# A change to a kernel

A Trainium2 kernel in raw Bass. Each change is traced through the code before it is run; then its result is given, and at the end why.

## The inputs

From the reference program:

~~~python
D_MODEL = 1024
BATCH = 1
SEQ = 2048
DEPTH = 1
DEC_BATCH = 8
DEC_SEQ = 8
PAST_LEN = 4096
PAGE_SIZE = 128
N_MIXERS = 4
W_GRP = D_MODEL // N_MIXERS
D_IN = 9 * W_GRP
LRU_HEADS = 4
LRU_HD = W_GRP // LRU_HEADS
LRU_CONV = 4
LRU_C = 8.0
SCONV_W = 3
S5_CH = 16
S5_GROUPS = W_GRP // S5_CH
S5_STATE = 64
ATT_HEADS = 4
HEAD_DIM = W_GRP // ATT_HEADS
PATTERNS = ((128, 1), (512, 4), (2048, 16))
MAX_WINDOW = 2048
Q_BLK = 128
REL_BUCKETS = 32
REL_MAX_DIST = 2048
N_GROUPS = 4
EXP_PER_GROUP = 8
N_EXPERTS = N_GROUPS * EXP_PER_GROUP
TOP_K = 2
D_EXPERT = 512
MOE_BLK = 128
EPS = 1e-6
NEG = -1e30
kernel_name = 'hybrid_parallel_groups_decode_step'
~~~

The reference program's inputs, by name, type and shape:

~~~text
x_prompt: float32 [1, 2048, 1024]
x_sample: float32 [8, 8, 1024]
c_prompt: float32 [1, 1024]
c_sample: float32 [8, 1024]
state_lru_h: float32 [1, 8, 256]
state_lru_conv: float32 [1, 8, 3, 256]
state_sconv: float32 [1, 8, 2, 256]
state_s5_re: float32 [1, 8, 16, 64]
state_s5_im: float32 [1, 8, 16, 64]
cache_win_k: float32 [1, 8, 2048, 4, 64]
cache_win_v: float32 [1, 8, 2048, 4, 64]
rel_bias: float32 [32, 4]
mod_w: float32 [1, 1024, 6144]
mod_b: float32 [1, 6144]
norm_mix: float32 [1, 1024]
norm_ffn: float32 [1, 1024]
w_in: float32 [1, 1024, 2304]
lru_conv_w: float32 [1, 4, 256]
lru_conv_b: float32 [1, 256]
lru_wa: float32 [1, 4, 64, 64]
lru_ba: float32 [1, 256]
lru_wx: float32 [1, 4, 64, 64]
lru_bx: float32 [1, 256]
lru_lambda: float32 [1, 256]
sconv_w: float32 [1, 3, 256]
s5_log_dt: float32 [1, 16]
s5_a_re: float32 [1, 16, 64]
s5_a_im: float32 [1, 16, 64]
s5_b_re: float32 [1, 16, 64, 16]
s5_b_im: float32 [1, 16, 64, 16]
s5_c_re: float32 [1, 16, 16, 64]
s5_c_im: float32 [1, 16, 16, 64]
s5_d: float32 [1, 256]
s5_glu_w: float32 [1, 256, 512]
s5_glu_b: float32 [1, 512]
q_norm: float32 [1, 64]
k_norm: float32 [1, 64]
out_norm: float32 [1, 1024]
w_out: float32 [1, 1024, 1024]
router_g_w: float32 [1, 1024, 4]
router_g_b: float32 [1, 4]
router_e_w: float32 [1, 1024, 32]
router_e_b: float32 [1, 32]
moe_w_gate: float32 [1, 32, 1024, 512]
moe_w_up: float32 [1, 32, 1024, 512]
moe_w_down: float32 [1, 32, 512, 1024]
~~~

## The kernel

This version passes the check below. Parts that the changes do not touch are left out, as marked.

~~~python
from contextlib import ExitStack
import numpy as np
import concourse.bass as bass
from concourse import mybir
F32 = mybir.dt.float32
I32 = mybir.dt.int32
ALU = mybir.AluOpType
ACT = mybir.ActivationFunctionType
AX = mybir.AxisListType
P = 128
D = 1024
KT = D // P
TP = 2048
NB, NS = 8, 8
T = TP + NB * NS
W = 256
NT = -(-T // P)
# ... lines 18 to 22 left out
NC = NCP + NB
GH = 8
# ... lines 25 to 35 left out
QB = 128
L1 = 384
# ... lines 38 to 49 stand in the diff
         "ld_x0", "ld_x1", "ld_x2", "ld_x3", "ld_x4", "lru_par", "lru_y", "lru_w", "lru_h", "lru_g", "mixer_done", "modT_mm",
         "modT_ready", "mod_mm", "mod_row", "mx_free0", "mx_free1", "mx_free2", "mx_free3", "mx_free4", "mx_full", "norm1_mm",
         "norm1_sq", "norm1_sqrt", "norm1_var", "norm1_x", "ones_ready", "out_normed", "out_sq", "out_sqrt", "out_var",
         "qk_ready", "qk_sq", "qk_sqrt", "qk_ss", "qkT_ready", "v_free", "v_mm", "s5_ang", "s5_et", "s5_ff", "s5_fin", "s5_g",
         "s5_h", "s5_kern", "s5_step", "s5_trig", "s5_y", "z_free", "z_mm"]
# ... lines 55 to 61 stand in the diff
          "st_out2", "st_out3"]
AGAIN = dict(zip(SECOND, FIRST))
def ring_plan(schedule, tiles):
    base, n = {}, 0
    for step in schedule:
        base[step] = n
        n += 0 if step == ("qkv", 0) else tiles.get(step[0], 0)
    return base
def build(nc, A, O):
    with ExitStack() as ctx:
        sems = {}
        def S(name):
            name = AGAIN.get(name, name)
            if name not in sems:
                sems[name] = ctx.enter_context(nc.semaphore(name))
            return sems[name]
        def linker(eng, name):
            count = [0]
            def link(ins):
                count[0] += 1
                ins.then_inc(S(name), 1)
                eng.wait_ge(S(name), count[0])
            return link
        arena = ctx.enter_context(nc.sbuf_tensor("arena", [P, 53200], F32))
        top = [0]
        def take(n, at=None):
            if at is None:
                at = top[0]
                top[0] += n
            assert at + n <= 53200, (at, n)
            return arena[:, at:at + n]
        bank = [ctx.enter_context(nc.psum_tensor(f"bank{i}", [P, 512], F32)) for i in range(8)]
        ident = take(P)
# ... lines 95 to 106 left out
        s5_at = top[0]
# ... lines 108 to 139 left out
        top[0] = h_at
# ... lines 141 to 163 left out
        top[0] = s5_at
# ... lines 165 to 179 left out
        xsq = take(1024)
        top[0] = s5_at
# ... lines 182 to 187 stand in the diff
        hh = take(512)
        hhT = take(512).rearrange("p (k t) -> p k t", k=4)
        yb = take(2 * 1024).rearrange("p (s d) -> p s d", s=2)
        dest = take(NT * 2).bitcast(I32).rearrange("p (i k) -> p i k", k=2)
        gate = take(NT * 2).rearrange("p (i k) -> p i k", k=2)
# ... lines 193 to 215 stand in the diff
        modw = take(4 * 4096, h_at).rearrange("p (n k m) -> p n k m", n=4, k=KT)
# ... lines 217 to 222 left out
        def dram(name, shape, dt=F32):
            return nc.dram_tensor(name, shape, dt).ap()
# ... lines 225 to 238 left out
        ye_d = dram("ye_d", (NSLOT, D))
        SCHEDULE = [("mod",), ("s5par",), ("norm1",), ("z", 0), ("z", 1), ("z", 2), ("z", 3), ("z", 4),
# ... lines 241 to 247 left out
        TILES = {"A": 10, "s5prep": 4, "s5": 16 + 4 + 1 + 8, "outA": 5, "outB": 5, "outC": 5, "glu": 20, "qkv": 1}
        base = ring_plan(SCHEDULE, TILES)
# ... lines 250 to 267 left out
        def parts(*steps):
            def f(step, i):
                for g, lag in steps:
                    if 0 <= i - lag < NT:
                        g(i - lag)
            return f
        def barrier(eng):
            def f(step, n):
                eng.sem_inc(S("phase"), 1)
                eng.wait_ge(S("phase"), 5 * n)
                if n == 1:
                    if eng is nc.sync:
                        for name in FIRST[:len(SECOND)]:
                            eng.sem_clear(S(name))
                        eng.drain().then_inc(S("cleared"), 1)
                    eng.wait_ge(S("cleared"), 1)
                    eng.sem_inc(S("second_part"), 1)
# ... lines 285 to 314 stand in the diff
            BLOCKS.append((0, n, slice(n * QB, (n + 1) * QB), slice(k0 * QB, (n + 1) * QB), range(k0, n + 1)))
        for r in range(4):
            for n in range(4):
                BLOCKS.append((1, 4 * r + n, slice(r + 4 * QB * n, r + 4 * (QB * (n + 1) - 1) + 1, 4),
                               slice(r, r + 4 * (QB * (n + 1) - 1) + 1, 4), range(4 * r, 4 * r + n + 1)))
# ... lines 320 to 322 left out
        def _(sp):
            def mod(step):
                sp.dma_start(vec, A["vec"]).then_inc(S("ld_vec"), 16)
                sp.dma_start(ident, A["ident"]).then_inc(S("ld_vec"), 16)
# ... lines 327 to 332 left out
                for n in range(12):
                    if n >= 4:
                        sp.wait_ge(S("mod_mm"), n - 3)
                    sp.dma_start(modw[:, n % 4], A["mod_w"][n]).then_inc(S(f"ld_modw{n % 4}"), 16)
            def norm1(step):
                sp.wait_ge(S("mod_mm"), 12)
                for c, (t0, w) in enumerate(CHUNKS):
                    sp.dma_start(hT[:, :, t0:t0 + w], A["xT"][:, :, t0:t0 + w]).then_inc(S(f"ld_x{c}"), 16)
            def z(step, i):
                if i >= 3:
                    sp.wait_ge(S("z_mm"), 5 * (i - 2))
# ... lines 344 to 350 stand in the diff
                if i == 0:
# ... lines 352 to 354 left out
                    sp.dma_start(wqkv, A["w_qkv"]).then_inc(S("ld_qkvw"), 16)
                    sp.dma_start(gain, A["qk_gain"]).then_inc(S("ld_qkvw"), 16)
# ... lines 357 to 362 left out
            def bar(step, n):
                if n == 1:
# ... lines 365 to 371 stand in the diff
                sp.dma_start(rbx[0:33], A["rbx"]).then_inc(S("ld_tab"), 16)
# ... lines 373 to 377 left out
                sp.dma_start(hsel, A["hsel"]).then_inc(S("ld_vn"), 16)
# ... lines 379 to 381 left out
                for h in range(4):
                    row = tab_d[h:h + 1]
# ... lines 384 to 426 left out
            def mrg(i):
# ... lines 428 to 442 left out
                sp.dma_start(xt[0:r, i % 2], A["x"][t0:t0 + r]).then_inc(S(f"ld_xt{i % 2}"), 16)
# ... lines 444 to 448 left out
            def route(step):
                for q in range(2):
                    sp.wait_ge(S(f"st_x1{q}"), 16 * (9 - q))
# ... lines 452 to 472 stand in the diff
                    if q == 0:
                        sp.dma_start(g2r[:, 0], mod_d[0:1, 5 * D:6 * D].broadcast_to([P, D])).then_inc(S("ld_g2"), 16)
                        for b in range(NB):
                            sp.dma_start(g2r[8 * b:8 * b + 8, 1], mod_d[1 + b:2 + b, 5 * D:6 * D].broadcast_to([8, D])).then_inc(S("ld_g2"), 16)
# ... lines 477 to 492 left out
        def _(pool):
# ... lines 494 to 505 left out
            def lru(step, j):
# ... lines 507 to 513 left out
                hh, cc = buf[7 + j], buf[0]
# ... lines 515 to 537 left out
            def s5(step, j):
# ... lines 539 to 547 left out
                yb = buf[7][:, 0:GH * NC].rearrange("p (g n) -> p g n", g=GH)
# ... lines 549 to 560 left out
            def out(step):
                row = {"outA": 0, "outB": 2, "outC": 4}[step[0]]
                pool.wait_ge(S("out_normed"), OUTN[step[0]])
                for j in range(2):
                    pool.dma_start(mix_d[row + j], buf[3 + j][:, 0:T]).then_inc(S("st_mixd"), 16)
# ... lines 566 to 570 left out
            def route(step):
# ... lines 572 to 578 stand in the diff
                pool.sem_inc(S("route_const"), 1)
# ... lines 580 to 587 left out
                pool.dma_start(toks, tok_d.rearrange("(p b) o -> p (b o)", p=P)).then_inc(S("ld_toks"), 16)
                pool.wait_ge(S("ld_toks"), 16)
# ... lines 590 to 610 stand in the diff
                    if q >= 4:
                        pool.wait_ge(S("comb_done"), q - 3)
                    for k in range(2):
                        pool.indirect_dma_start(out=cy[0:r, q % 4, k], out_offset=None, in_=ye_d,
                                                in_offset=bass.IndirectOffsetOnAxis(ap=dest[0:r, q, k:k + 1], axis=0)).then_inc(S(f"ld_cy{q % 4}"), 16)
# ... lines 616 to 618 left out
        def _(act):
# ... lines 620 to 710 left out
            def out(step):
                act.wait_ge(S("mixer_done"), ORD[step])
                for j in range(2):
                    link(act.activation(buf[j][:, 0:T], buf[7 + j][:, 0:T], ACT.Square))
                act.sem_inc(S("out_sq"), 1)
                act.wait_ge(S("out_var"), OUTN[step[0]])
                link(act.activation(buf[2][:, 0:T], buf[2][:, 0:T], ACT.Sqrt))
                act.sem_inc(S("out_sqrt"), 1)
# ... lines 719 to 743 left out
            def bar(step, n):
                if n == 1:
                    for q in range(2):
# ... lines 747 to 753 stand in the diff
                    w = min(512, L1 + L2 + L3 - 512 * c)
                    act.wait_ge(S("tab_mm"), c + 1)
                    link(act.copy(tabs[0:4, 512 * c:512 * c + w], bank[c][0:4, 0:w]))
# ... lines 757 to 783 left out
                    act.sem_inc(S("smp_exp"), 1)
# ... lines 785 to 826 left out
            def route(step):
                act.wait_ge(S("rt_x"), 1)
                link(act.activation(rs[:, 0, :, 0:4], rs[:, 0, :, 0:4], ACT.Exp))
                link(act.activation(rs[:, 1, :, 0], rs[:, 1, :, 0], ACT.Exp))
# ... lines 831 to 871 stand in the diff
        @block.vector
        def _(dve):
            link = linker(dve, "dve_own")
            TT, STT, TS = dve.tensor_tensor, dve.scalar_tensor_tensor, dve.tensor_scalar
            def bc(ap, w):
                return ap.unsqueeze(2).broadcast_to([ap.shape[0], ap.shape[1], w])
            def s5par(step):
                ar, ai, ldt, stp, ex, ang, mag, co, si, abr, abi, zr, zi, m8, t1, t2 = (s5p[:, n] for n in range(16))
                BX, BY, CX, CY = (s5b[:, n] for n in range(4))
# ... lines 881 to 1034 left out
            def s5prep(step, j):
                X, Y, CX, CY = (s5b[:, n, GH * j:GH * j + GH] for n in range(4))
                gs = slice(GH * j, GH * j + GH)
# ... lines 1038 to 1065 left out
            def s5(step, j):
                gs = slice(GH * j, GH * j + GH)
# ... lines 1068 to 1133 left out
            def out(step):
                row = {"outA": 0, "outB": 2, "outC": 4}[step[0]]
                for c, (t0, w) in enumerate(CHUNKS):
                    n = base[step] + c
                    dve.wait_ge(S("mx_full"), n + 1)
                    link(TS(buf[2][:, t0:t0 + w], mx(n)[:, 0:w], 1.0 / W, EPS, ALU.mult, ALU.add))
                    dve.sem_inc(S(f"mx_free{n % RB}"), 1)
                dve.sem_inc(S("out_var"), 1)
                dve.wait_ge(S("out_sqrt"), OUTN[step[0]])
                link(dve.reciprocal(buf[2][:, 0:T], buf[2][:, 0:T]))
                for j in range(2):
                    link(STT(buf[3 + j][:, 0:T], buf[7 + j][:, 0:T], V("out_norm", row + j), buf[2][:, 0:T], ALU.mult, ALU.mult))
                dve.sem_inc(S("out_normed"), 1)
                dve.wait_ge(S("st_mixd"), 32 * OUTN[step[0]])
                dve.sem_inc(S("mixer_done"), 1)
# ... lines 1149 to 1169 left out
            def att(step):
# ... lines 1171 to 1193 left out
                def outs(u):
                    if u % 4 == 3:
                        bk = u // 4
# ... lines 1197 to 1229 left out
                    dve.sem_inc(S("smp_max"), 1)
# ... lines 1231 to 1238 left out
                    dve.sem_inc(S("smp_o"), 1)
# ... lines 1240 to 1290 left out
            def nrm(i):
# ... lines 1292 to 1303 left out
                link(STT(h, x1[0:r, i % 2], ss, g[0:r, 1], ALU.mult, ALU.mult))
                link(TT(h, h, g[0:r, 2], ALU.add))
# ... lines 1306 to 1311 stand in the diff
                link(dve.tensor_copy(blk0, blk_i))
                it4 = io32[:, 0:4].unsqueeze(1).broadcast_to([P, NT, 4])
                it32 = io32.unsqueeze(1).broadcast_to([P, NT, 32])
                m1, m2, gx = rs[:, 2, :, 0], rs[:, 2, :, 1], rs[:, 0, :, 0:4]
# ... lines 1316 to 1332 left out
                dve.sem_inc(S("rt_x"), 1)
# ... lines 1334 to 1336 left out
                dve.sem_inc(S("rt_oh"), 1)
# ... lines 1338 to 1343 left out
                cnt, pad, ends, bs, on = (re_[:, n] for n in range(5))
# ... lines 1345 to 1355 left out
                for k, oh in enumerate((oh1, oh2)):
                    link(TT(t, oh, R, ALU.mult))
                    link(dve.tensor_reduce(slot[:, 0, :, k], t, AX.X, ALU.add))
                flat = slot.rearrange("p n i k -> p n (i k)")
# ... lines 1360 to 1381 stand in the diff
                link(dve.tensor_reduce(gp, gx, AX.X, ALU.add))
                link(dve.reciprocal(gp, gp))
                link(TS(p1, ex, 1.0, None, ALU.add))
                link(dve.reciprocal(p1, p1))
# ... lines 1386 to 1418 stand in the diff
                    r = rows(q)
# ... lines 1420 to 1432 left out
        def _(pe):
            mm = pe.matmul
# ... lines 1435 to 1534 left out
            def out(step):
                pe.wait_ge(S("out_sq"), OUTN[step[0]])
                for c, (t0, w) in enumerate(CHUNKS):
                    n = base[step] + c
                    mx_take(pe, n)
                    for j in range(2):
                        ins = mm(mx(n)[:, 0:w], ones, buf[j][:, t0:t0 + w], start=(j == 0), stop=(j == 1))
                    ins.then_inc(S("mx_full"), 1)
# ... lines 1543 to 1570 left out
            def att(step):
# ... lines 1572 to 1581 left out
                def turn(u):
                    vt = BLOCKS[u // 4][4]
                    pe.wait_ge(S("att_exp"), u + 1)
                    if u >= 2:
                        pe.wait_ge(S("att_ptA" if u % 2 else "att_ptV"), u // 2)
                    for c in range(len(vt)):
                        ins = pe.transpose(bank[2 + u % 2][:, c * P:(c + 1) * P], pp[:, u % 4, c * P:(c + 1) * P], ident)
                    ins.then_inc(S("att_pT"), 1)
                def pv(u):
                    ps, n, q, k, vt = BLOCKS[u // 4]
                    h, bk = u % 4, u // 4
# ... lines 1593 to 1607 left out
            def smp(step):
# ... lines 1609 to 1611 left out
                for hf in range(2):
                    for b4 in range(4):
# ... lines 1614 to 1618 left out
                        for c, (c0, w) in enumerate(((0, 512), (512, 512), (1024, 256))):
                            for hp in range(2):
                                mm(bank[c][rr, 0:w], qb[:, b, hp, :], kc[:, b % 2, hp, c0:c0 + w], start=(hp == 0), stop=(hp == 1),
                                   tile_position=(0, 32 * b4))
# ... lines 1623 to 1638 left out
                    for b4 in range(4):
# ... lines 1640 to 1644 left out
                        mm(bank[6][rr, 0:256], spt[0:8, 10, rr], vn[0:8, b], start=False, stop=True,
                           tile_position=(0, 32 * b4)).then_inc(S("smp_pv"), 1)
# ... lines 1647 to 1676 left out
            def logits(i):
# ... lines 1678 to 1683 left out
                mm(bank[5][0:r, 0:36], ones[0:1, 0:r], rb[0:1, :], start=False, stop=True).then_inc(S("lg_mm"), 1)
            def route(step):
                pe.wait_ge(S("rt_oh"), 1)
                pe.wait_ge(S("route_const"), 1)
                mf = rt[2].rearrange("p i e -> p (i e)")
                mm(bank[0][:, :], tri, mf[:, 0:512], start=True, stop=True)
                mm(bank[1][:, 0:32], tri, mf[:, 512:544], start=True, stop=True)
                mm(bank[2][:, :], ones, mf[:, 0:512], start=True, stop=True)
# ... lines 1692 to 1753 stand in the diff
def _bucket(n):
# ... lines 1755 to 1768 left out
        add = np.where(n > 0, np.log(np.maximum(n, 1)), NEG)
# ... lines 1770 to 1778 left out
def layout(i):
# ... lines 1780 to 1789 left out
    two = lambda v: np.asarray(v)[0].reshape(-1, 2, P).transpose(2, 1, 0).reshape(P, -1)
# ... lines 1791 to 1835 left out
def kernel(**inputs):
# ... lines 1837 to 1840 left out
    A = {n: nc.dram_tensor(n, a.shape, mybir.dt.from_np(a.dtype), kind="ExternalInput").ap() for n, a in arrays.items()}
# ... lines 1842 to 1856 left out
~~~

## The check

Each version is built for the chip and then run in the instruction-level simulator with its race detector on. The run must end, and the outputs must be finite and agree with the reference within bounds. A version can fail by a data race, a semaphore race, a deadlock, NaN or inf, wrong values, a read of memory that it has not written, or a refusal by the build. The simulator fills memory that was never written with NaN and refuses most reads of bytes that still belong to an earlier tile.

## Change 1, to the kernel above

~~~diff
--- before.py
+++ after.py
@@ -38,12 +38,13 @@
 L2 = 640
 L3 = 2064
 GRP, EPG, NE = 4, 8, 32
-MOEB = 256
-NBLK = (2 * T + NE * (MOEB - 1)) // MOEB
-NSUB = 2 * NBLK
-NSLOT = NBLK * MOEB
-LAST = NBLK // 2 - 1
-assert NBLK % 2 == 0
+MOEB = 128
+NPAIR = 66
+NSLOT = NPAIR * MOEB
+LAST = NPAIR // 2 - 1
+HB = 64
+LOW, HIGH = slice(0, HB), slice(HB, P)
+assert NPAIR >= (2 * T + NE * (MOEB - 1)) // MOEB
 DE = 512
 FIRST = ["c_silu", "glu_done", "glu_gelu", "glu_y", "h_ready", "hs_ready", "ld_modw0", "ld_modw1",
          "ld_modw2", "ld_modw3", "ld_qkvw", "ld_s5", "ld_vec", "ld_gatew", "ld_wz0", "ld_wz1", "ld_wz2",
@@ -55,7 +56,7 @@
 SECOND = ["att_exp", "att_max", "att_o", "att_pT", "att_ptA", "att_ptV", "att_pv", "att_s", "comb_done", "dest_ready", "g_mm",
           "h2T_mm", "h2T_ready", "h2_ready", "h2_stored", "hT_mm", "hT_ready", "h_ready2", "lg_free", "lg_mm", "mrg_d",
           "mrg_e", "mrg_o", "mrg_sqrt", "mrg_ss", "odT_mm", "odT_ready", "prj_free", "prj_mm", "qb_ready",
-          "route_const", "route_done", "rt_e", "rt_mm", "rt_oh", "rt_x", "silu", "smp_exp", "smp_max", "smp_o", "smp_pT",
+          "route_const", "route_done", "rt_e", "rt_mm", "rt_oh", "w_first", "rt_x", "silu", "smp_exp", "smp_max", "smp_o", "smp_pT",
           "smp_pt", "smp_pv", "smp_s", "tok_copied", "u_mm", "x1_ready", "x1_sqrt", "x1_ss", "x1_var", "xT_mm", "xtA", "xtV",
           "yA", "yV", "y_mm", "tab_mm", "tab_done",
           "ld_cx0", "ld_cx1", "ld_cx2", "ld_cx3", "ld_g2", "st_out0", "st_out1",
@@ -182,6 +183,7 @@
         wg = take(2 * 4096).rearrange("p (s k n) -> p s k n", s=2, k=KT)
         wu = take(2 * 4096).rearrange("p (s k n) -> p s k n", s=2, k=KT)
         wd = take(2 * 4096).rearrange("p (s k n) -> p s k n", s=2, k=4)
+        xg_at = top[0]
         xg = take(2 * 1024).rearrange("p (s d) -> p s d", s=2)
         xgT = take(2 * 1024).rearrange("p (s k t) -> p s k t", s=2, k=KT)
         gs = take(512)
@@ -193,23 +195,23 @@
         tdst = take(NT * 2).bitcast(I32).rearrange("p (i k) -> p i k", k=2)
         slot = take(3 * NT * 2).rearrange("p (n i k) -> p n i k", n=3, k=2)
         tids = take(NT).bitcast(I32)
-        toks = take(NSUB).bitcast(I32)
+        toks = take(NPAIR).bitcast(I32)
         tokc = take(2).bitcast(I32)
-        bexp = take(NBLK).bitcast(I32)
-        used = take(NSUB).bitcast(I32)
-        zero_i = take(NSUB).bitcast(I32)
+        used, two, par, wland = (take(NPAIR).bitcast(I32) for _ in range(4))
+        wfree = take(NE).bitcast(I32)
+        zero_i = take(NPAIR).bitcast(I32)
         rt = [take(NT * 32).rearrange("p (i e) -> p i e", i=NT) for _ in range(6)]
         rs = take(NT * 8 * 3).rearrange("p (n i e) -> p n i e", n=3, i=NT)
         re_ = take(32 * 6).rearrange("p (n e) -> p n e", n=6)
         io32 = take(32)
         tri = take(P)
-        blk0 = take(NSUB)
-        zsum = take(NSUB)
+        blk0 = take(NPAIR)
+        zsum = take(4 * NPAIR).rearrange("p (n b) -> p n b", n=4)
         assert top[0] <= 53200, top[0]
         io_i = rs.rearrange("p n i e -> p (n i e)")[:, 0:32].bitcast(I32)
-        blk_i = rs.rearrange("p n i e -> p (n i e)")[:, 32:32 + NSUB].bitcast(I32)
-        cmpb = take(NSUB * 32, s5_at).rearrange("p (b e) -> p b e", b=NSUB)
-        cmpc = take(NSUB * 32, s5_at + NSUB * 32).rearrange("p (b e) -> p b e", b=NSUB)
+        blk_i = rs.rearrange("p n i e -> p (n i e)")[:, 32:32 + NPAIR].bitcast(I32)
+        cmpb = take(NPAIR * 32, xg_at).rearrange("p (b e) -> p b e", b=NPAIR)
+        cmpc = take(NPAIR * 32, xg_at + NPAIR * 32).rearrange("p (b e) -> p b e", b=NPAIR)
         cy = take(4 * 2048, s5_at).rearrange("p (s k d) -> p s k d", s=4, k=2)
         cx = take(4 * 1024, s5_at + 8192).rearrange("p (s d) -> p s d", s=4)
         g2r = take(2048, s5_at + 8192 + 4096).rearrange("p (n d) -> p n d", n=2)
@@ -285,30 +287,21 @@
             return f
         def rows(i):
             return min(P, T - i * P)
-        def flag(eng, b):
-            return eng.value_load(used[0:1, bass.ds(b, 1)], min_val=0, max_val=1)
-        def if_used(eng, u, work, signals):
-            if u is None:
-                work()
-                return
-            with eng.If(u > 0):
-                work()
-            with eng.Else():
-                for name, before, n in signals:
-                    if not (isinstance(before, int) and before == 0):
-                        eng.wait_ge(S(name), before)
-                    eng.sem_inc(S(name), n)
-        def quads(eng, sub, signals):
-            for q in range(4):
-                sub(0, q, None if q == 0 or eng is nc.gpsimd else flag(eng, q))
+        def entry(eng, row, n, lo=0, hi=1):
+            return eng.value_load(row[0:1, bass.ds(n, 1)], min_val=lo, max_val=hi)
+        def skipped(eng, signals):
+            for name, before, n in signals:
+                eng.wait_ge(S(name), before)
+                eng.sem_inc(S(name), n)
+        def groups(eng, body, signals):
+            body(0)
             with eng.Fori(1, LAST) as it:
-                four(eng, it, sub, signals)
-            four(eng, LAST, sub, signals)
-        def four(eng, it, sub, signals):
-            def work():
-                for q in range(4):
-                    sub(it, q, None if q == 0 or eng is nc.gpsimd else flag(eng, it * 4 + q))
-            if_used(eng, flag(eng, it * 4), work, signals(it))
+                with eng.If(entry(eng, used, it * 2) > 0):
+                    body(it)
+                with eng.Else():
+                    skipped(eng, signals(it))
+            with eng.If(entry(eng, used, LAST * 2) > 0):
+                body(LAST)
         BLOCKS = []
         for n in range(TP // QB):
             k0 = max(n - 1, 0)
@@ -344,7 +337,9 @@
                 sp.dma_start(wz[:, i % 3], A["w_z"][i]).then_inc(S(f"ld_wz{i % 3}"), 16)
                 if i == 0:
                     sp.wait_ge(S("zero_ready"), 1)
-                m = NSUB // 12
+                m = NPAIR // 11
+                if i == 11:
+                    return
                 dst = ye_d[i * m * P:(i + 1) * m * P].rearrange("(p n) (h d) -> p (n h) d", p=P, h=2)
                 sp.dma_start(dst, zero.unsqueeze(1).broadcast_to([P, 2 * m, 512])).then_inc(S("st_zero_ye"), 16)
             def qkv(step, i):
@@ -365,7 +360,7 @@
                     for q in range(2):
                         sp.wait_ge(S(f"st_k{q}"), 16 * (9 - q))
                     sp.wait_ge(S("st_qkT"), 16 * NT)
-                    sp.wait_ge(S("st_zero_ye"), 16 * 12)
+                    sp.wait_ge(S("st_zero_ye"), 16 * 11)
                 barrier(sp)(step, n)
             def tab(step):
                 sp.dma_start(tabc[0:33], A["tabc"]).then_inc(S("ld_tab"), 16)
@@ -452,21 +447,15 @@
                     sp.wait_ge(S(f"st_h2{q}"), 16 * (9 - q))
                 sp.sem_inc(S("h2_stored"), 1)
             def moe(step):
-                sp.wait_ge(S("route_done"), 1)
-                parts = (("g_mm", wg, A["wg"]), ("u_mm", wu, A["wu"]), ("y_mm", wd, A["wd"]))
-                def sub(it, q, u):
-                    if q % 2:
-                        return
-                    b, s = it * 4 + q, q // 2
-                    e = sp.value_load(bexp[0:1, bass.ds(it * 2 + s, 1)], min_val=0, max_val=NE - 1)
-                    def work():
-                        for name, w, src in parts:
-                            if not isinstance(it, int) or it > 0:
-                                sp.wait_ge(S(name), b - 2)
-                            sp.dma_start(w[:, s].rearrange("p k n -> p (k n)"),
-                                         src[bass.ds(e, 1)].rearrange("o p n -> (o p) n")).then_inc(S(f"ld_{name}{s}"), 16)
-                    if_used(sp, u, work, [(f"ld_{name}{s}", it * 16, 16) for name, w, src in parts])
-                quads(sp, sub, lambda it: [(f"ld_{name}{s}", it * 16, 16) for name, w, src in parts for s in range(2)])
+                for e in range(NE):
+                    s = e % 2
+                    if e == 2:
+                        sp.wait_ge(S("route_done"), 1)
+                    free = entry(sp, wfree, e - 2, 1, NPAIR + 1) if e >= 2 else None
+                    for name, used_by, w in (("wg", "g_mm", wg), ("wu", "u_mm", wu), ("wd", "y_mm", wd)):
+                        if e >= 2:
+                            sp.wait_ge(S(used_by), free)
+                        sp.dma_start(w[:, s].rearrange("p k n -> p (k n)"), A[name][e]).then_inc(S(f"ld_{name}{s}"), 16)
             def comb(step):
                 for q in range(NT):
                     r, t0 = rows(q), q * P
@@ -572,7 +561,7 @@
                 link(pool.memset(zero_i, 0))
                 link(pool.iota(tids, pattern=[[P, NT]], base=0, channel_multiplier=1))
                 link(pool.iota(io_i, pattern=[[1, 32]], base=-64, channel_multiplier=0))
-                link(pool.iota(blk_i, pattern=[[P, NSUB]], base=0, channel_multiplier=0))
+                link(pool.iota(blk_i, pattern=[[P, NPAIR]], base=0, channel_multiplier=0))
                 link(pool.memset(tri, 1.0))
                 link(pool.affine_select(out=tri, in_=tri, compare_op=ALU.is_gt, fill=0.0, base=0, pattern=[[1, P]], channel_multiplier=-1))
                 pool.dma_start(tok_d.rearrange("(p b) o -> p (b o)", p=P), zero_i).then_inc(S("st_zero"), 16)
@@ -590,21 +579,26 @@
                 pool.wait_ge(S("h2_stored"), 1)
                 pool.wait_ge(S("route_done"), 1)
             def moe(step):
-                def sub(it, q, u):
-                    b, s = it * 4 + q, q % 2
-                    if not (isinstance(b, int) and b < 2):
+                def pair(b, s, turn):
+                    if turn is not None:
                         pool.wait_ge(S("xT_mm"), 2 * b - 2)
                         pool.sem_inc(S("xg_turn"), 1)
-                        pool.wait_ge(S(f"ld_xg{s}"), it * 32 + 16 * (q // 2))
+                        pool.wait_ge(S(f"ld_xg{s}"), turn * 16)
                     pool.tensor_copy(tokc[:, s:s + 1], toks[:, bass.ds(b, 1)]).then_inc(S("tok_copied"), 1)
                     pool.wait_ge(S("tok_copied"), b + 1)
                     pool.sem_inc(S("xg_turn"), 1)
                     pool.indirect_dma_start(out=xg[:, s], out_offset=None, in_=h2_d,
                                             in_offset=bass.IndirectOffsetOnAxis(ap=tokc[:, s:s + 1], axis=0)).then_inc(S(f"ld_xg{s}"), 16)
-                    if q == 3:
-                        for n in range(2):
-                            pool.wait_ge(S(f"ld_xg{n}"), it * 32 + 32)
-                quads(pool, sub, lambda it: [("tok_copied", it * 4, 4)])
+                def body(it):
+                    if isinstance(it, int) and it == LAST:
+                        return
+                    for s in range(2):
+                        pair(it * 2 + 2 + s, s, it + 1)
+                    for s in range(2):
+                        pool.wait_ge(S(f"ld_xg{s}"), it * 16 + 32)
+                pair(0, 0, None)
+                pair(1, 1, None)
+                groups(pool, body, lambda it: [("tok_copied", it * 2 + 2, 2)])
             def comb(step):
                 for q in range(NT):
                     r = rows(q)
@@ -747,7 +741,7 @@
                         act.wait_ge(S(f"st_v{q}"), 16 * (9 - q))
                 if n == 4:
                     for q in range(2):
-                        act.wait_ge(S(f"st_ye{q}"), 16 * NSUB // 2)
+                        act.wait_ge(S(f"st_ye{q}"), 16 * NPAIR // 2)
                 barrier(act)(step, n)
             def tab(step):
                 for c in range(7):
@@ -831,41 +825,48 @@
                 act.sem_inc(S("rt_e"), 1)
             def moe(step):
                 act.wait_ge(S("route_done"), 1)
-                def xt_half(b, s, u):
-                    def work():
-                        act.wait_ge(S("xT_mm"), b * 2 + 2)
-                        act.copy(xgT[:, s, 4:8], bank[1][:, :].rearrange("p (k t) -> p k t", k=4)).then_inc(S("xtA"), 1)
-                    if_used(act, u, work, [("xtA", b, 1)])
-                def silu(b, u):
-                    def work():
-                        act.wait_ge(S("g_mm"), b + 1)
-                        if not (isinstance(b, int) and b == 0):
-                            act.wait_ge(S("h_ready2"), b)
+                def xt_half(n, s):
+                    act.wait_ge(S("xT_mm"), n * 2 + 2)
+                    act.copy(xgT[:, s, 4:8], bank[1][:, :].rearrange("p (k t) -> p k t", k=4)).then_inc(S("xtA"), 1)
+                def silu(n):
+                    def ready():
+                        act.wait_ge(S("g_mm"), n + 2)
+                        if not (isinstance(n, int) and n == 0):
+                            act.wait_ge(S("h_ready2"), n)
+                    with act.If(entry(act, two, n) > 0):
+                        ready()
                         act.activation(gs, bank[2][:, :], ACT.Silu).then_inc(S("silu"), 1)
-                    if_used(act, u, work, [("silu", b, 1)])
-                def sub(it, q, u):
-                    b, s = it * 4 + q, q % 2
-                    first = isinstance(b, int) and b < 2
-                    stored = it * 32 + 16 * (q // 2)
+                    with act.Else():
+                        ready()
+                        act.activation(gs[LOW], bank[2][HIGH, :], ACT.Silu).then_inc(S("silu"), 1)
+                def out(n, s, stored):
+                    def ready():
+                        act.wait_ge(S("y_mm"), n + 2)
+                        if stored is not None:
+                            act.wait_ge(S(f"st_ye{s}"), stored)
+                    with act.If(entry(act, two, n) > 0):
+                        ready()
+                        act.copy(yb[:, s, 512:1024], bank[5][:, :]).then_inc(S("yA"), 1)
+                    with act.Else():
+                        ready()
+                        act.copy(yb[LOW, s, 512:1024], bank[5][HIGH, :]).then_inc(S("yA"), 1)
+                    act.wait_ge(S("yA"), n + 1)
+                    act.wait_ge(S("yV"), n + 1)
+                    act.dma_start(ye_d[bass.ds(n * P, P)], yb[:, s]).then_inc(S(f"st_ye{s}"), 16)
+                def body(it):
                     last = isinstance(it, int) and it == LAST
-                    if not (last and q == 3):
-                        silu(b + 1, flag(act, b + 1))
-                    if not (last and q >= 2):
-                        xt_half(b + 2, s, flag(act, b + 2))
-                    def work():
-                        act.wait_ge(S("y_mm"), b + 1)
-                        if not first:
-                            act.wait_ge(S(f"st_ye{s}"), stored)
-                        act.copy(yb[:, s, 512:1024], bank[5][:, :]).then_inc(S("yA"), 1)
-                        act.wait_ge(S("yA"), b + 1)
-                        act.wait_ge(S("yV"), b + 1)
-                        act.dma_start(ye_d[bass.ds(b * P, P)], yb[:, s]).then_inc(S(f"st_ye{s}"), 16)
-                    if_used(act, u, work, [("yA", b, 1), (f"st_ye{s}", stored, 16)])
-                xt_half(0, 0, None)
-                silu(0, None)
-                xt_half(1, 1, flag(act, 1))
-                quads(act, sub, lambda it: [("silu", it * 4 + 1, 4), ("xtA", it * 4 + 2, 4), ("yA", it * 4, 4),
-                                            ("st_ye0", it * 32, 32), ("st_ye1", it * 32, 32)])
+                    for s in range(2):
+                        n = it * 2 + s
+                        if not (last and s == 1):
+                            silu(n + 1)
+                        if not last:
+                            xt_half(n + 2, s)
+                        out(n, s, None if isinstance(it, int) and it == 0 else it * 16)
+                xt_half(0, 0)
+                silu(0)
+                xt_half(1, 1)
+                groups(act, body, lambda it: [("silu", it * 2 + 1, 2), ("xtA", it * 2 + 2, 2), ("yA", it * 2, 2),
+                                              ("st_ye0", it * 16, 16), ("st_ye1", it * 16, 16)])
             run({"mod": mod, "s5par": s5par, "norm1": norm1, "z": z, "A": lru, "s5": s5, "glu": glu,
                  "outA": out, "outB": out, "outC": out, "qkv": qkv, "bar": bar, "tab": tab, "att": att, "smp": smp,
                  "row": parts((nrm, 2), (mrg, 0), (logits, 3), (turned, 2)), "route": route, "moe": moe})
@@ -1306,6 +1307,8 @@
                 dve.sem_inc(S("h2_ready"), 1)
             def route(step):
                 g, e = lg[:, :, 0:4], lg[:, :, 4:36]
+                link(dve.memset(hh[HIGH], 0.0))
+                link(dve.memset(yb[HIGH], 0.0))
                 link(dve.memset(lg[64:128, NT - 1], 0.0))
                 dve.wait_ge(S("route_const"), 1)
                 link(dve.tensor_copy(io32, io_i))
@@ -1360,22 +1363,31 @@
                 link(TS(flat[:, 1], flat[:, 0], 1.0 / P, -(P - 1.0) / (2 * P), ALU.mult, ALU.add))
                 link(TS(flat[:, 1], flat[:, 1], 12582912.0, None, ALU.add))
                 link(TS(flat[:, 1], flat[:, 1], 12582912.0, None, ALU.subtract))
-                link(TS(flat[:, 2], flat[:, 0], float(NSUB), None, ALU.mult))
-                link(STT(tdst.rearrange("p i k -> p (i k)"), flat[:, 1], 1.0 - P * NSUB, flat[:, 2], ALU.mult, ALU.add))
+                link(TS(flat[:, 2], flat[:, 0], float(NPAIR), None, ALU.mult))
+                link(STT(tdst.rearrange("p i k -> p (i k)"), flat[:, 1], 1.0 - P * NPAIR, flat[:, 2], ALU.mult, ALU.add))
                 dve.sem_inc(S("dest_ready"), 1)
                 link(dve.tensor_copy(dest, slot[:, 0]))
                 def over(ap):
-                    return ap[0:1].unsqueeze(1).broadcast_to([1, NSUB, 32])
-                link(TT(cmpb[0:1], over(ends), bc(blk0[0:1], 32), ALU.is_le))
-                link(dve.tensor_reduce(zsum[0:1], cmpb[0:1], AX.X, ALU.add))
-                link(TS(zsum[0:1], zsum[0:1], float(NE - 1), None, ALU.min))
-                link(dve.tensor_copy(bexp[0:1], zsum[0:1].rearrange("p (b two) -> p b two", two=2)[:, :, 0]))
+                    return ap[0:1].unsqueeze(1).broadcast_to([1, NPAIR, 32])
+                first = bc(blk0[0:1], 32)
+                ex_, fl, end, z4 = (zsum[0:1, n] for n in range(4))
+                dve.wait_ge(S("h2_stored"), 1)
+                link(TT(cmpc[0:1], over(ends), first, ALU.is_le))
+                link(dve.tensor_reduce(ex_, cmpc[0:1], AX.X, ALU.add))
+                link(TT(cmpb[0:1], over(bs), first, ALU.is_le))
+                link(TT(cmpb[0:1], cmpb[0:1], cmpc[0:1], ALU.subtract))
                 link(TT(cnt, cnt, bs, ALU.add))
-                link(TT(cmpb[0:1], over(bs), bc(blk0[0:1], 32), ALU.is_le))
-                link(TT(cmpc[0:1], over(cnt), bc(blk0[0:1], 32), ALU.is_gt))
-                link(TT(cmpb[0:1], cmpb[0:1], cmpc[0:1], ALU.mult))
-                link(dve.tensor_reduce(zsum[0:1], cmpb[0:1], AX.X, ALU.add))
-                link(dve.tensor_copy(used[0:1], zsum[0:1]))
+                link(TT(cmpb[0:1], cmpb[0:1], over(cnt), ALU.mult))
+                link(dve.tensor_reduce(end, cmpb[0:1], AX.X, ALU.add))
+                link(STT(two[0:1], blk0[0:1], float(HB), end, ALU.add, ALU.is_lt))
+                link(TT(used[0:1], blk0[0:1], end, ALU.is_lt))
+                link(TS(ex_, ex_, float(NE - 1), None, ALU.min))
+                link(TS(fl, ex_, 0.5, -0.25, ALU.mult, ALU.add))
+                link(TS(fl, fl, 12582912.0, None, ALU.add))
+                link(TS(fl, fl, 12582912.0, None, ALU.subtract))
+                link(STT(par[0:1], fl, -2.0, ex_, ALU.mult, ALU.add))
+                link(TS(wland[0:1], fl, 16.0, 16.0, ALU.mult, ALU.add))
+                link(TS(wfree[0:1], ends[0:1], 1.0 / MOEB, 1.0, ALU.mult, ALU.add))
                 dve.sem_inc(S("route_done"), 1)
                 dve.wait_ge(S("rt_e"), 1)
                 gp, ex, p1 = rs[:, 2, :, 0], rs[:, 1, :, 0], rs[:, 1, :, 1]
@@ -1386,33 +1398,50 @@
                 link(TT(gate[:, :, 0], p1, gp, ALU.mult))
                 link(TT(gate[:, :, 1], gate[:, :, 0], ex, ALU.mult))
             def moe(step):
-                def xt_half(b, s, u):
-                    def work():
-                        dve.wait_ge(S("xT_mm"), b * 2 + 1)
-                        dve.tensor_copy(xgT[:, s, 0:4], bank[0][:, :].rearrange("p (k t) -> p k t", k=4)).then_inc(S("xtV"), 1)
-                    if_used(dve, u, work, [("xtV", b, 1)])
-                def sub(it, q, u):
-                    b, s = it * 4 + q, q % 2
-                    first = isinstance(b, int) and b < 2
+                def xt_half(n, s):
+                    dve.wait_ge(S("xT_mm"), n * 2 + 1)
+                    dve.tensor_copy(xgT[:, s, 0:4], bank[0][:, :].rearrange("p (k t) -> p k t", k=4)).then_inc(S("xtV"), 1)
+                def hidden(n):
+                    def ready():
+                        dve.wait_ge(S("silu"), n + 1)
+                        dve.wait_ge(S("u_mm"), n + 2)
+                        if not (isinstance(n, int) and n == 0):
+                            dve.wait_ge(S("hT_mm"), n)
+                    with dve.If(entry(dve, two, n) > 0):
+                        ready()
+                        TT(hh, gs, bank[3][:, :], ALU.mult).then_inc(S("h_ready2"), 1)
+                    with dve.Else():
+                        ready()
+                        TT(hh[LOW], gs[LOW], bank[3][LOW, :], ALU.mult).then_inc(S("h_ready2"), 1)
+                def hturned(n):
+                    dve.wait_ge(S("hT_mm"), n + 1)
+                    dve.wait_ge(S("y_mm"), n + 1)
+                    dve.tensor_copy(hhT, bank[6][:, :].rearrange("p (k t) -> p k t", k=4)).then_inc(S("hT_ready"), 1)
+                def out(n, s, stored):
+                    def ready():
+                        dve.wait_ge(S("y_mm"), n + 2)
+                        if stored is not None:
+                            dve.wait_ge(S(f"st_ye{s}"), stored)
+                    with dve.If(entry(dve, two, n) > 0):
+                        ready()
+                        dve.tensor_copy(yb[:, s, 0:512], bank[4][:, :]).then_inc(S("yV"), 1)
+                    with dve.Else():
+                        ready()
+                        dve.tensor_copy(yb[LOW, s, 0:512], bank[4][LOW, :]).then_inc(S("yV"), 1)
+                def body(it):
                     last = isinstance(it, int) and it == LAST
-                    def hidden():
-                        dve.wait_ge(S("silu"), b + 1)
-                        dve.wait_ge(S("u_mm"), b + 1)
-                        TT(hh, gs, bank[3][:, :], ALU.mult).then_inc(S("h_ready2"), 1)
-                        dve.wait_ge(S("hT_mm"), b + 1)
-                        dve.tensor_copy(hhT, bank[6][:, :].rearrange("p (k t) -> p k t", k=4)).then_inc(S("hT_ready"), 1)
-                    if_used(dve, u, hidden, [("h_ready2", b, 1), ("hT_ready", b, 1)])
-                    if not (last and q >= 2):
-                        xt_half(b + 2, s, flag(dve, b + 2))
-                    def work():
-                        dve.wait_ge(S("y_mm"), b + 1)
-                        if not first:
-                            dve.wait_ge(S(f"st_ye{s}"), it * 32 + 16 * (q // 2))
-                        dve.tensor_copy(yb[:, s, 0:512], bank[4][:, :]).then_inc(S("yV"), 1)
-                    if_used(dve, u, work, [("yV", b, 1)])
-                xt_half(0, 0, None)
-                xt_half(1, 1, flag(dve, 1))
-                quads(dve, sub, lambda it: [("h_ready2", it * 4, 4), ("hT_ready", it * 4, 4), ("xtV", it * 4 + 2, 4), ("yV", it * 4, 4)])
+                    for s in range(2):
+                        n = it * 2 + s
+                        hturned(n)
+                        if not last:
+                            xt_half(n + 2, s)
+                        if not (last and s == 1):
+                            hidden(n + 1)
+                        out(n, s, None if isinstance(it, int) and it == 0 else it * 16)
+                xt_half(0, 0)
+                hidden(0)
+                xt_half(1, 1)
+                groups(dve, body, lambda it: [("hT_ready", it * 2, 2), ("xtV", it * 2 + 2, 2), ("h_ready2", it * 2 + 1, 2), ("yV", it * 2, 2)])
             def comb(step):
                 dve.wait_ge(S("ld_g2"), 16 * 9)
                 for q in range(NT):
@@ -1692,62 +1721,88 @@
                 mm(bank[3][:, 0:32], ones, mf[:, 512:544], start=True, stop=True).then_inc(S("rt_mm"), 1)
             def moe(step):
                 pe.wait_ge(S("route_done"), 1)
-                def turn(it, q, u):
-                    s = q % 2
+                for name in ("g_mm", "u_mm", "y_mm"):
+                    pe.sem_inc(S(name), 1)
+                def turn(n, s, landed):
                     x = xg[:, s].rearrange("p (q k) -> p k q", k=KT)
-                    def work():
-                        pe.wait_ge(S(f"ld_xg{s}"), it * 32 + 16 * (q // 2) + 16)
+                    pe.wait_ge(S(f"ld_xg{s}"), landed)
+                    if not (isinstance(n, int) and n == 0):
+                        pe.wait_ge(S("xtA"), n)
+                        pe.wait_ge(S("xtV"), n)
+                    for h in range(2):
+                        for k in range(4):
+                            ins = pe.transpose(bank[h][:, k * P:(k + 1) * P], x[:, 4 * h + k, :], ident)
+                        ins.then_inc(S("xT_mm"), 1)
+                def choose(f, n, s):
+                    t, w = entry(pe, two, n), entry(pe, par, n)
+                    with pe.If(t > 0):
+                        with pe.If(w > 0):
+                            f(n, s, 1, True)
+                        with pe.Else():
+                            f(n, s, 0, True)
+                    with pe.Else():
+                        with pe.If(w > 0):
+                            f(n, s, 1, False)
+                        with pe.Else():
+                            f(n, s, 0, False)
+                def up(n, s, w, full):
+                    r = entry(pe, wland, n, 16, 16 * NE // 2)
+                    pe.wait_ge(S(f"ld_wg{w}"), r)
+                    pe.wait_ge(S(f"ld_wu{w}"), r)
+                    pe.wait_ge(S("xtA"), n + 1)
+                    pe.wait_ge(S("xtV"), n + 1)
+                    if not (isinstance(n, int) and n == 0):
+                        pe.wait_ge(S("h_ready2"), n)
+                    if full:
+                        for bk, m, name in ((2, wg, "g_mm"), (3, wu, "u_mm")):
+                            for k in range(KT):
+                                ins = mm(bank[bk][:, :], xgT[:, s, k, :], m[:, w, k, :], start=(k == 0), stop=(k == KT - 1))
+                            ins.then_inc(S(name), 1)
+                        return
+                    for k in range(KT):
+                        gate = mm(bank[2][HIGH, :], xgT[:, s, k, LOW], wg[:, w, k, :], start=(k == 0), stop=(k == KT - 1), tile_position=(0, HB))
+                        rise = mm(bank[3][LOW, :], xgT[:, s, k, LOW], wu[:, w, k, :], start=(k == 0), stop=(k == KT - 1), tile_position=(0, 0))
+                    gate.then_inc(S("g_mm"), 1)
+                    rise.then_inc(S("u_mm"), 1)
+                def hturn(n):
+                    hq = hh.rearrange("p (q k) -> p k q", k=4)
+                    pe.wait_ge(S("h_ready2"), n + 1)
+                    if not (isinstance(n, int) and n == 0):
+                        pe.wait_ge(S("hT_ready"), n)
+                    for k in range(4):
+                        ins = pe.transpose(bank[6][:, k * P:(k + 1) * P], hq[:, k, :], ident)
+                    ins.then_inc(S("hT_mm"), 1)
+                def down(n, s, w, full):
+                    r = entry(pe, wland, n, 16, 16 * NE // 2)
+                    pe.wait_ge(S(f"ld_wd{w}"), r)
+                    if not (isinstance(n, int) and n == 0):
+                        pe.wait_ge(S("yA"), n)
+                        pe.wait_ge(S("yV"), n)
+                    pe.wait_ge(S("hT_ready"), n + 1)
+                    if full:
                         for h in range(2):
                             for k in range(4):
-                                ins = pe.transpose(bank[h][:, k * P:(k + 1) * P], x[:, 4 * h + k, :], ident)
-                            ins.then_inc(S("xT_mm"), 1)
-                    if_used(pe, u, work, [("xT_mm", (it * 4 + q) * 2, 2)])
-                def up(w, bk, sem, it, q, u):
-                    b, s, ws = it * 4 + q, q % 2, q // 2
-                    def work():
-                        pe.wait_ge(S("xtA"), b + 1)
-                        pe.wait_ge(S("xtV"), b + 1)
-                        pe.wait_ge(S(f"ld_{sem}{ws}"), it * 16 + 16)
-                        if sem == "g_mm" and not (isinstance(b, int) and b == 0):
-                            pe.wait_ge(S("silu"), b)
-                        for k in range(KT):
-                            ins = mm(bank[bk][:, :], xgT[:, s, k, :], w[:, ws, k, :], start=(k == 0), stop=(k == KT - 1))
-                        ins.then_inc(S(sem), 1)
-                    if_used(pe, u, work, [(sem, b, 1)])
-                def after(it, q, n):
-                    return (it, q + n) if q + n < 4 else (it + 1, q + n - 4)
-                def sub(it, q, u):
-                    b, ws = it * 4 + q, q // 2
-                    first = isinstance(b, int) and b == 0
+                                ins = mm(bank[4 + h][:, :], hhT[:, k, :], wd[:, w, k, 512 * h:512 * h + 512], start=(k == 0), stop=(k == 3))
+                    else:
+                        for k in range(4):
+                            mm(bank[4][LOW, :], hhT[:, k, LOW], wd[:, w, k, 0:512], start=(k == 0), stop=(k == 3), tile_position=(0, 0))
+                            ins = mm(bank[5][HIGH, :], hhT[:, k, LOW], wd[:, w, k, 512:1024], start=(k == 0), stop=(k == 3), tile_position=(0, HB))
+                    ins.then_inc(S("y_mm"), 1)
+                def body(it):
                     last = isinstance(it, int) and it == LAST
-                    up(wu, 3, "u_mm", it, q, u)
-                    if not (last and q == 3):
-                        up(wg, 2, "g_mm", *after(it, q, 1), flag(pe, b + 1))
-                    def hturn():
-                        hq = hh.rearrange("p (q k) -> p k q", k=4)
-                        pe.wait_ge(S("h_ready2"), b + 1)
-                        for k in range(4):
-                            ins = pe.transpose(bank[6][:, k * P:(k + 1) * P], hq[:, k, :], ident)
-                        ins.then_inc(S("hT_mm"), 1)
-                    if_used(pe, u, hturn, [("hT_mm", b, 1)])
-                    if not (last and q >= 2):
-                        turn(*after(it, q, 2), flag(pe, b + 2))
-                    def down():
-                        pe.wait_ge(S("hT_ready"), b + 1)
-                        pe.wait_ge(S(f"ld_y_mm{ws}"), it * 16 + 16)
-                        if not first:
-                            pe.wait_ge(S("yA"), b)
-                            pe.wait_ge(S("yV"), b)
-                        for h in range(2):
-                            for k in range(4):
-                                ins = mm(bank[4 + h][:, :], hhT[:, k, :], wd[:, ws, k, 512 * h:512 * h + 512], start=(k == 0), stop=(k == 3))
-                        ins.then_inc(S("y_mm"), 1)
-                    if_used(pe, u, down, [("y_mm", b, 1)])
-                turn(0, 0, None)
-                up(wg, 2, "g_mm", 0, 0, None)
-                turn(0, 1, flag(pe, 1))
-                quads(pe, sub, lambda it: [("u_mm", it * 4, 4), ("g_mm", it * 4 + 1, 4), ("hT_mm", it * 4, 4),
-                                           ("xT_mm", it * 8 + 4, 8), ("y_mm", it * 4, 4)])
+                    for s in range(2):
+                        n = it * 2 + s
+                        if not (last and s == 1):
+                            choose(up, n + 1, 1 - s)
+                        hturn(n)
+                        if not last:
+                            turn(n + 2, s, it * 16 + 32)
+                        choose(down, n, s)
+                turn(0, 0, 16)
+                choose(up, 0, 0)
+                turn(1, 1, 16)
+                groups(pe, body, lambda it: [("g_mm", it * 2 + 2, 2), ("u_mm", it * 2 + 2, 2), ("hT_mm", it * 2, 2), ("xT_mm", it * 4 + 4, 4),
+                                             ("y_mm", it * 2 + 1, 2)])
             run({"mod": mod, "norm1": norm1, "z": z, "A": lru, "s5prep": s5prep, "s5": s5, "glu": glu,
                  "outA": out, "outB": out, "outC": out, "qkv": qkv, "bar": barrier(pe), "tab": tab, "att": att, "smp": smp,
                  "row": parts((prj, 1), (logits, 3), (mrg, 0), (turn_h2, 2)), "route": route, "moe": moe})
~~~

### Trace

1. The hunks in diff order:
 - Constants: MOEB 128, NPAIR 66, LAST 32, NSLOT 8448.
 - `SECOND` gains `"w_first"`.
 - Layout adds `xg_at`, `two`, `par`, `wland`, `wfree` and a larger `zsum`; `cmpb`/`cmpc` move to `xg_at`.
 - Helpers `quads`/`four`/`if_used` become `groups`/`skipped`.
 - The zero fill of `ye_d` goes to 11 steps.
 - SP `moe` loads weights per expert, the first two before `route_done`.
 - Pool `moe` works on pairs.
 - ACT barrier count becomes `16 * NPAIR // 2`, and ACT `moe` is rewritten.
 - DVE `route` adds memsets of `hh` and `yb` and new tables; DVE `moe` is rewritten.
 - PE `moe` is rewritten with half-width matmuls in banks 2 to 5.

2. Semaphore names. `FIRST` holds 8+9+12+10+9+12+7 = 67 names. `SECOND` held 11+10+9+11+12+5+7+2 = 67 and now holds 68. Does the shift leave a name without a cleared semaphore? `zip` drops only the last name, `st_out3`, so `S("st_out3")` creates its own semaphore starting at zero. The others map onto names that `FIRST[:len(SECOND)]` clears. `w_first` is neither waited nor incremented in the printed lines. One semaphore more is held; the Trainium skill gives 256 per core, and the printed names stay well below that, though the total cannot be formed.

3. Zero fill. `m = 66 // 11 = 6`, and 11 steps of 6 blocks cover 66 blocks. Step 11 returns after its weight load. The barrier waits for `16 * 11`, which matches.

4. Space. The old small arrays take 96+48+96+96+96+96 = 528 words. The new ones take 66+4·66+32+66+66+264 = 758 words. Growth is 230 words, or 920 bytes per partition; the total cannot be formed. `cmpb` and `cmpc` take 4224 words over `xg`, `xgT` (4096) and 128 words of `gs`. Those buffers get moe data only after `route_done`, so that reuse closes.

5. Route tables. `ex_` counts ends at or below the block start, which is the expert number. `end` sums `cnt + bs` for the one expert holding the block. `fl` rounds ex/2 − 0.25, which is floor(ex/2). `par` is ex − 2·fl, and `wland` is 16·fl + 16. For ex = 5: fl 2, par 1, wland 48, the third load in slot 1. Past all experts the two masks cancel, `end` is 0 and `used` is 0. `ex_` is clipped to 31, giving par 1 and wland 256, the sixteenth load. Correct.

6. Weight reuse on SP. `wfree` is ends/128 + 1. After `up(n)`, `g_mm` is n + 2 because of the initial `pe.sem_inc(S(name), 1)`. If c blocks end expert e−2, the last one is c−1 and leaves `g_mm` at c+1, equal to `wfree`. `y_mm` after `down(n)` is also n + 2. An expert with no tokens would let load e be issued without load e−2 known to have landed. That needs an empty expert, and the printed lines do not show the routing, so it is only possible.

7. First weight loads. `ld_wg0` is issued after SP's own `route`, which waits only for the `st_x1` and `st_h2` stores. Does a PE read of the last row tile's `h2T` share these bytes? The row layout from `s5_at` stands in lines 165 to 179, left out, as do the last logits reads. The same holds for the new memsets of `hh[HIGH]` and `yb[HIGH]`. A race here is possible but not shown.

8. Pool. `pair(2, 0, 1)` waits `xT_mm >= 2` (turn 0 done) and `ld_xg0 >= 16`. At it = 0 the body ends with `ld_xg` at 32 on each slot, and PE `turn(2, 0, 32)` waits for that. At it = 31 the gather for blocks 64 and 65 waits for `ld_xg >= 31*16 + 32 = 528`, matching 1 + 32 gathers. `tok_copied` before body(it) is 2it + 2, as the skip list has it. At LAST the body returns at once, and no consumer waits for more.

9. Trips on PE, ACT and DVE. Prologue: turn 0 gives `xT_mm` 2, `up(0)` gives `g_mm` 2, turn 1 gives `xT_mm` 4. DVE `hidden(0)` waits `silu >= 1` and `u_mm >= 2`, both met. Body 0: `up(1)` waits `xtA`, `xtV >= 2` and `h_ready2 >= 1`, met by the prologues. `hturn(0)` leads to `hturned(0)`, then `turn(2)`, then `xt_half(2)` with `xT_mm >= 5`. `hidden(1)` waits `hT_mm >= 1`, and `down(0)` waits `hT_ready >= 1`. No cycle appears. Before body(it) the counts are `g_mm` 2it+2, `hT_mm` 2it, `xT_mm` 4it+4, `y_mm` 2it+1, `silu` 2it+1, `xtA` 2it+2, `yA` 2it, `st_ye` 16it. Every skip tuple agrees, and `skipped` waits for the prior count before adding, so a trailing sequencer increment cannot overtake an in-flight matmul.

10. Half blocks. `gate` goes to `bank[2][HIGH]` at tile (0, 64) and `rise` to `bank[3][LOW]` at (0, 0): 64 output partitions whose start equals the column tile, as the Trainium skill's tensor-engine page requires. Both use separate banks, so their `start` flags do not clear each other. ACT reads `bank[2][HIGH]` into `gs[LOW]`, 64 partitions each. `hturn` reads all of `hh`, and its high half was set by the memset. The `yb` high half is likewise written before its first store.

11. Last trip. `groups` runs body(0), then trips 1 to 31, then `with eng.If(entry(eng, used, LAST * 2) > 0): body(LAST)`. Here LAST·2 = 64. Can block 64 be used? T = 2112, so there are 4224 assignments. With padding to 128 over 32 experts the bound is (4224 + 32·127) // 128 = 8288 // 128 = 64 blocks, indices 0 to 63. So `used[64]` is 0 for every routing, and body(32) never runs. This last `If` has no `Else`, whereas the removed `four(eng, LAST, sub, signals)` passed through `if_used`, which supplied the signals.

12. Who needs those signals? ACT's barrier 4 has `act.wait_ge(S(f"st_ye{q}"), 16 * NPAIR // 2)`, which is 528 per slot. `st_ye0` gains 16 in body(0) and 16 in each of 31 trips, by store or by `skipped`: 32·16 = 512. The removed version reached 48·16 = 768 = `16 * NSUB // 2`, the Else of LAST included. Nothing printed adds the missing 16. ACT stops before `eng.sem_inc(S("phase"), 1)`, so `phase` never reaches 5·4 and the other engines wait too.

13. Is SP safe before that? `wfree` is at most 65, and `g_mm` ends at 66 and `y_mm` at 65 after trip 31, so all weight loads are issued. The hang is at the barrier.

14. Ranking. The missing 16 on `st_ye0` and `st_ye1` is certain on every schedule and every routing. The early weight loads over row buffers (step 7) would come earlier but rest on omitted lines, and the empty-expert overwrite (step 6) depends on data. The forecast is a hang of ACT at barrier 4, with every engine held behind it.

Verdict before the run: it deadlocks (chance of passing: 4 in 100).

### Result

The version deadlocked.

~~~text
DeadlockException: Deadlock detected!
simulate(): machine quiescent with 5 timeline(s) still parked — deadlock:
  The program has branches, so an instruction said to be still to come may never run.
  Core 0: ACT is stuck at I-4858 (EventSemaphore, just after kernel.py:855): st_ye0 (Sem238) is 512 and must be >= 528. ACT I-4831 (DMACopy, kernel.py:855) would have added 16, but ACT has gone past it and it hasn't run.
  Core 0: PL is stuck at I-1558 (RegisterMove, just before kernel.py:608): phase (Sem127) is 19 and must be >= 20. ACT I-4858 (EventSemaphore, just after kernel.py:855) would add 1, but ACT is stuck at it.
  Core 0: DVE is stuck at I-9745 (EventSemaphore, just before kernel.py:1453): phase (Sem127) is 19 and must be >= 20. ACT I-4858 (EventSemaphore, just after kernel.py:855) would add 1, but ACT is stuck at it.
  Core 0: PE is stuck at I-15606 (UnconditionalBranch, just after kernel.py:1789): phase (Sem127) is 19 and must be >= 20. ACT I-4858 (EventSemaphore, just after kernel.py:855) would add 1, but ACT is stuck at it.
  Core 0: SP is stuck at I-1077 (DMACopy, kernel.py:463): phase (Sem127) is 19 and must be >= 20. ACT I-4858 (EventSemaphore, just after kernel.py:855) would add 1, but ACT is stuck at it.
~~~

## Trying a fix

Steps 11 and 12 found this fault. ACT I-4858 is barrier 4's wait: st_ye0 stays at 512 against 528, because the last `If` in `groups` has no `Else`. The other four engines see phase at 19 of 20 only as a consequence.

~~~diff
--- before.py
+++ after.py
@@ -303,4 +303,6 @@
             with eng.If(entry(eng, used, LAST * 2) > 0):
                 body(LAST)
+            with eng.Else():
+                skipped(eng, signals(LAST))
         BLOCKS = []
         for n in range(TP // QB):
~~~

With it = 32, ACT waits for 512 and adds 16 on st_ye0 and st_ye1, giving 528. The other skip waits also match: g_mm 66, y_mm 65, xT_mm 132, tok_copied 66, h_ready2 65. Each engine adds only after the counts it found, as in earlier trips. The added counts have no later printed waiter besides barrier 4. The remaining risk is `comb` and the final values, which the hang kept from being checked. Chance of passing: 88 in 100.

The patched version passed the check.

The pass confirms the missing `Else` as the fault and, beyond it, that `comb` and the outputs agree with the reference for these inputs, though the patched version was not run on a chip. It cures the fault: the skipped final trip now adds its counts, each after the engine's earlier ones. It adds no needless order and gives up no part of the change. No other printed guarded trip lacks its `Else`.

## Why change 1 failed

The code's own count decides the case: a fixed total waited for after a loop must be reached by every path through it. Before the change, `four(eng, LAST, sub, signals)` went through `if_used`, whose `Else` supplied the counts of a skipped final trip. A chip would be harmed too: the Trainium skill's page on debugging hangs lists unsatisfiable semaphore waits as a cause.

The trace in hindsight. Steps 11 and 12 decided it, with the right cause. Step 8 is false in one place: "the gather for blocks 64 and 65 waits for `ld_xg >= 31*16 + 32 = 528`". Each of those gathers waits for `turn * 16` = 512; 528 is waited for after both are issued. Step 7 rested on left-out lines, and step 6 on routing that is not printed. The patched version still has both places, and its pass shows no fault for these inputs in the simulator. Whether these inputs leave any expert empty is not printed, and the chip is not settled by that pass. Step 9's finding of no cycle fits the message, since every engine reached barrier 4.

To carry over. When a loop helper with conditional bodies is rewritten, check that every guarded trip, the peeled last one included, adds when skipped each semaphore count that a later wait relies on, and compare the sum with the fixed total waited for afterwards. A count that no later wait needs may differ: `body(LAST)` on Pool would add nothing to `tok_copied`, while the new `Else` adds 2.
